# A change to a kernel

A Trainium2 kernel in Tile. Each change is traced through the code before it is run; then its result is given, and at the end why.

## The inputs

From the reference program:

~~~python
D_MODEL = 1024
BATCH = 1
SEQ = 512
DEPTH = 2
CTX_LEN = 256
GRID_W = 64
A_WIDTH = 512
A_GROUPS = 4
CHUNK = 128
B_HEADS = 8
B_QK_DIM = 64
B_V_DIM = 2 * B_QK_DIM
B_WIDTH = B_HEADS * B_V_DIM
QK_COLS = 2 * B_HEADS * B_QK_DIM
Q_BLOCK = 128
ROPE_THETA = 10000.0
C_WIDTH = 512
CONV_W = 3
N_BRANCH = 3
D_FF = 2816
EPS = 1e-6
A_U = 0
A_V = A_U + A_WIDTH
B_Q = A_V + A_WIDTH
B_K = B_Q + QK_COLS
B_V = B_K + QK_COLS
C_IN = B_V + B_WIDTH
GATE = C_IN + 3 * C_WIDTH
IN_COLS = GATE + N_BRANCH * D_MODEL
kernel_name = 'hybrid_sgu_diffattn_shortconv_dit'
_drawn_inputs = setup_inputs
def setup_inputs(seed: int = 0) -> dict:
    key = jax.random.key(seed)
    ks = jax.random.split(key, 32)
    D = D_MODEL
    def nrm(k, shape, scale):
        return jax.random.normal(k, shape, jnp.float32) * scale
    return {
        'x': nrm(ks[0], (BATCH, SEQ, D), 1.0),
        'c': nrm(ks[1], (BATCH, D), 1.0),
        'ctx': nrm(ks[2], (BATCH, CTX_LEN, D), 1.0),
        'c_ctx': nrm(ks[3], (D,), 1.0),
        'ada_w': nrm(ks[4], (DEPTH, D, 6 * D), 0.5 * D ** -0.5),
        'ada_b': nrm(ks[5], (DEPTH, 6 * D), 0.02),
        'norm1_g': 1.0 + nrm(ks[6], (DEPTH, D), 0.02),
        'norm2_g': 1.0 + nrm(ks[7], (DEPTH, D), 0.02),
        'w_in': nrm(ks[8], (DEPTH, D, IN_COLS), D ** -0.5),
        'sgu_ln_g': 1.0 + nrm(ks[9], (DEPTH, A_WIDTH), 0.02),
        'sgu_w': nrm(ks[10], (DEPTH, A_GROUPS, CHUNK, CHUNK), CHUNK ** -0.5),
        'sgu_b': 1.0 + nrm(ks[11], (DEPTH, A_GROUPS, CHUNK), 0.02),
        'q_norm_g': 1.0 + nrm(ks[12], (DEPTH, B_QK_DIM), 0.02),
        'k_norm_g': 1.0 + nrm(ks[13], (DEPTH, B_QK_DIM), 0.02),
        'lam_q1': nrm(ks[14], (DEPTH, B_QK_DIM), 0.1),
        'lam_k1': nrm(ks[15], (DEPTH, B_QK_DIM), 0.1),
        'lam_q2': nrm(ks[16], (DEPTH, B_QK_DIM), 0.1),
        'lam_k2': nrm(ks[17], (DEPTH, B_QK_DIM), 0.1),
        'subln_g': 1.0 + nrm(ks[18], (DEPTH, B_V_DIM), 0.02),
        'conv_w': nrm(ks[19], (DEPTH, CONV_W, C_WIDTH), CONV_W ** -0.5),
        'w_br_a': nrm(ks[20], (DEPTH, A_WIDTH, D), A_WIDTH ** -0.5),
        'w_br_b': nrm(ks[21], (DEPTH, B_WIDTH, D), B_WIDTH ** -0.5),
        'w_br_c': nrm(ks[22], (DEPTH, C_WIDTH, D), C_WIDTH ** -0.5),
        'w_out': nrm(ks[23], (DEPTH, D, D), D ** -0.5),
        'ffn_up': nrm(ks[24], (DEPTH, D, 2 * D_FF), D ** -0.5),
        'ffn_conv_w': nrm(ks[25], (DEPTH, CONV_W, 2 * D_FF), CONV_W ** -0.5),
        'ffn_conv_b': nrm(ks[26], (DEPTH, 2 * D_FF), 0.02),
        'ffn_down': nrm(ks[27], (DEPTH, D_FF, D), D_FF ** -0.5),
    }
def setup_inputs(seed=0):
    import zlib
    import numpy as np
    out = dict(_drawn_inputs(seed))
    spreads = {}
    factors = {'norm1_g': 4.613,
     'norm2_g': 17.838,
     'sgu_ln_g': 50.845,
     'sgu_b': 50.054,
     'q_norm_g': 32.15,
     'k_norm_g': 27.687,
     'lam_q1': 3.558,
     'lam_k1': 11.266,
     'lam_q2': 3.613,
     'lam_k2': 4.852,
     'subln_g': 200.0,
     'ffn_conv_b': 21.031}
    for name, (base, spread) in spreads.items():
        noise = np.random.default_rng([zlib.crc32(name.encode()), seed]).standard_normal(out[name].shape)
        drawn = base * np.exp(spread * noise) if base else spread * noise
        out[name] = __import__('jax').numpy.asarray(drawn.astype(out[name].dtype))
    for name, factor in factors.items():
        out[name] = (out[name] * factor).astype(out[name].dtype)
    return out
~~~

## The kernel

This version passes the check below. Parts that the changes do not touch are left out, as marked.

~~~python
import math
from contextlib import ExitStack
from itertools import islice
import numpy as np
import concourse.bass as bass
import concourse.tile as tile
from concourse import mybir
from concourse.masks import make_identity
F32 = mybir.dt.float32
F32R = mybir.dt.float32r
I32 = mybir.dt.int32
AF = mybir.ActivationFunctionType
ALU = mybir.AluOpType
AX = mybir.AxisListType
PSUM = bass.MemoryType.PSUM
DRAM = bass.MemoryType.DRAM
NL, NC, T, D = 512, 256, 768, 1024
NH, QD, VD = 8, 64, 128
FF = 2816
NFT = FF // 128
EPS = 1e-6
GROUPS = [(0, 8), (8, 16), (16, 22)]
C_U, C_VS, C_Q, C_K, C_V, C_C, C_G = 0, 512, 1024, 2048, 3072, 4096, 5632
PC_ADAB, PC_N1, PC_N2, PC_CW, PC_FW, PC_FB, PC_SUB, PC_LNG = 0, 48, 56, 64, 76, 208, 252, 253
PC_N = 257
RW_QG, RW_KG, RW_QS, RW_KS, RW_LAM, RW_N = 0, 64, 128, 192, 256, 512
N_HALF = 2 * (NH * 3 + 12 + 4 + 4 + 24 + 8 + 8 + 8 + 44 + 24)
N_ADA = 4 * 24
N_LAST = 3
N_VS = 2
def weave(*gens, tick=lambda: None):
    act = [[g, 0.0, float(tot)] for g, tot in gens]
    while act:
        act.sort(key=lambda e: e[1] / e[2])
        e = act[0]
        try:
            e[1] += next(e[0])
        except StopIteration:
            act.remove(e)
        tick()
class Stream:
    def __init__(self, nc, dram, pool, rbufs, sbufs):
        self.nc, self.dram, self.pool = nc, dram, pool
        self.rbufs, self.sbufs = rbufs, sbufs
        self.lo_eng, self.late = nc.vector, False
        self.keys, self.loaded, self.split, self.done, self.want = [], 0, 0, 0, 0
        self.raw, self.hl, self.pend = {}, {}, []
    def load_to(self, n):
        self.want = max(self.want, min(n, N_HALF))
        while self.loaded < min(self.want, self.done + self.rbufs):
            i = self.loaded
            t = self.pool.tile([128, 1024], F32, tag="wraw", bufs=self.rbufs, name="wraw")
            self.nc.sync.dma_start(t, self.dram[i])
            self.raw[i] = t
            self.loaded += 1
    def low(self, upto=N_HALF):
        while self.pend and self.pend[0][0] <= upto:
            i, raw, hi, lo = self.pend.pop(0)
            self.lo_eng.tensor_tensor(lo, raw, hi.bitcast(F32), ALU.subtract)
            self.done += 1
        self.load_to(0)
    def split_to(self, n):
        n = min(n, N_HALF)
        while self.split < n:
# ... lines 65 to 69 left out
            hi = self.pool.tile([128, 1024], F32R, tag="whi", bufs=self.sbufs, name="whi")
            lo = self.pool.tile([128, 1024], F32R, tag="wlo", bufs=self.sbufs, name="wlo")
            self.nc.scalar.copy(hi, raw)
            self.pend.append((i, raw, hi, lo))
            self.hl[i] = (hi, lo)
# ... lines 75 to 77 left out
    def take(self, *key, ahead=1):
        i = len(self.keys)
        self.keys.append(key)
        self.split_to(i + 1 + ahead)
        self.low(i)
        self.load_to(i + 1 + ahead + self.rbufs)
        return self.hl.pop(i)
    def ahead(self):
        i = len(self.keys) + 2
        self.split_to(i)
        self.load_to(i + self.rbufs)
class Raw:
    def __init__(self, nc, dram, pool, bufs):
        self.nc, self.dram, self.pool, self.bufs, self.limit = nc, dram, pool, bufs, 0
        self.keys, self.loaded, self.raw = [], 0, {}
    def load_to(self, n):
        while self.loaded < min(n, self.limit):
            i = self.loaded
            t = self.pool.tile([128, 1024], F32, tag="araw", bufs=self.bufs, name="araw")
            self.eng.dma_start(t, self.dram[i])
            self.raw[i] = t
            self.loaded += 1
    def start(self, pool, chunks, bufs, eng):
        self.eng = eng
        self.pool, self.bufs = pool, bufs
        self.limit = len(self.keys) + 4 * chunks
        self.load_to(len(self.keys) + min(bufs, 2))
    def take(self, *key):
        i = len(self.keys)
        self.keys.append(key)
        self.load_to(i + 1)
        return self.raw.pop(i)
class Net:
    def __init__(self, tc, d, out):
        self.tc, self.nc, self.d, self.out = tc, tc.nc, d, out
        self.later, self.pre, self.cp, self.defer = [], {}, {}, None
        self.bg = iter(())
        self.np = 0
        self.sq_eng = self.nc.vector
    def rsqrt(self, pool, v, n, tag):
        y = pool.tile([128, n], F32, tag=tag + "y", bufs=1, name="rsy")
        t = pool.tile([128, n], F32, tag=tag + "t", bufs=1, name="rst")
        nv = pool.tile([128, n], F32, tag=tag + "n", bufs=1, name="rsn")
        self.rsqrt_in(y, v, t, nv)
        return y
    def rsqrt_in(self, y, v, t, nv):
        for _ in self.rsqrt_ops(y, v, t, nv):
            pass
    def rsqrt_ops(self, y, v, t, nv):
        nc = self.nc
# ... lines 128 to 132 left out
        for _ in range(3):
# ... lines 134 to 139 left out
    def tick(self, n):
        for _ in islice(self.bg, n):
            pass
    def split(self, hi, lo, x):
        self.nc.scalar.copy(hi, x)
        self.nc.vector.tensor_tensor(lo, x, hi.bitcast(F32), ALU.subtract)
    def gemm(self, w, ks, xs, segs, pss, c0=0, first=True, last=True):
# ... lines 147 to 159 left out
    def fm(self, key, ks=None, xs=None, segs=None, w=None, c0=0, ahead=True):
        segs = segs or self.segs
        w = w or self.ws.take(*key)
        pss = [self.mm.tile([128, 512], F32, tag="mm", name="mm") for _ in segs]
        self.gemm(w, ks or list(range(8)), xs or self.h, segs, pss, c0)
        if ahead:
            self.ws.ahead()
            self.flush()
        return pss
    def flush(self):
        todo, self.later = self.later, []
        for f in todo:
            f()
    def ada_fin(self, cols, l, n):
        for s, c in enumerate(cols):
            self.nc.vector.tensor_tensor(self.mod[l][s][:, 4 * n:4 * n + 4], c,
                                         self.pc[l][:, PC_ADAB + 4 * n:PC_ADAB + 4 * n + 4], ALU.add)
    def ada_pe(self, l, n):
        nc = self.nc
        ps = self.ad.tile([128, 512], F32, tag="ad", name="ad")
# ... lines 180 to 188 left out
        rows = self.small.tile([2, 512], F32, tag="adarow", bufs=1, name="adarow")
        nc.scalar.copy(rows, ps[0:2, :])
        yield 1000
        def fin():
            pt = self.ad.tile([128, 512], F32, tag="ad", name="ad")
            for i in range(4):
                nc.tensor.transpose(pt[:, 2 * i:2 * i + 2], rows[:, i * 128:(i + 1) * 128], self.ident[0:2, 0:2])
            pv = pt[:, 0:8].rearrange("p (i s) -> p s i", s=2)
            self.ada_fin([pv[:, s, :] for s in range(2)], l, n)
        yield fin
    def ada_dve(self, l, n):
        nc = self.nc
        ns = 2 if l == 0 or n < 4 else 1
        acc = [self.ast.pool.tile([128, 512], F32, tag=f"aacc{s}", bufs=2, name="aacc") for s in range(ns)]
# ... lines 203 to 215 left out
        def fin():
            pt = self.ad.tile([128, 512], F32, tag="ad", name="ad")
            for s in range(ns):
                for i in range(4):
                    nc.tensor.matmul(pt[:, 4 * s + i:4 * s + i + 1], lhsT=acc[s][:, i * 128:(i + 1) * 128],
                                     rhs=self.ones[:, 0:1], start=True, stop=True)
            self.ada_fin([pt[:, 4 * s:4 * s + 4] for s in range(ns)], l, n)
        yield fin
    def ada_rows(self, pool):
        self.srow = pool.tile([128, 1024, 2], F32, tag="srow", bufs=1, name="srow")
        self.nc.gpsimd.dma_start(self.srow.rearrange("p k s -> p (k s)"), self.sscr[0:1, :].to_broadcast([128, 2048]))
        self.junk = lambda: pool.tile([128, 512], F32, tag="junk", bufs=1, name="junk")
    def ada_t(self, l, n):
        nc = self.nc
        ns = 2 if l == 0 or n < 4 else 1
        acc = self.small.tile([128, 3, 4], F32, tag="aacc", bufs=2, name="aacc")
# ... lines 232 to 259 left out
    def scales(self, l, which):
        ns = 2 if l == 0 or which == 0 else 1
        b0 = 24 * which
        return [(self.small.tile([128, 8], F32, tag=f"A{s}", bufs=2, name="acol"), self.mod[l][s][:, b0:b0 + 8])
                for s in range(ns)]
    def scales_set(self, sc, l, which, c0=0, c1=8):
        g = (PC_N1, PC_N2)[which]
        for s, (a, _) in enumerate(sc):
            self.nc.vector.scalar_tensor_tensor(a[:, c0:c1], self.mod[l][s][:, 24 * which + 8 + c0:24 * which + 8 + c1],
                                                1.0, self.pc[l][:, g + c0:g + c1], ALU.add, ALU.mult)
    def sq_acc(self, pool, k, x, o, m):
        nc = self.nc
        if k == 0:
            if o == 0:
                self.acc = pool.tile([128, T], F32, tag="nacc", bufs=1, name="nacc")
            nc.scalar.activation(self.acc[:, o:o + m], x, AF.Square)
        else:
            if self.defer is None:
                s = pool.tile([128, T], F32, tag="nsq", bufs=2, name="nsq")[:, :m]
            else:
                s = pool.tile([128, 256], F32, tag="nsb", bufs=2, name="nsb")[:, :m]
            nc.scalar.activation(s, x, AF.Square)
            add = lambda: self.sq_eng.tensor_tensor(self.acc[:, o:o + m], self.acc[:, o:o + m], s, ALU.add)
            if self.defer is None:
                add()
            else:
                self.defer.append(add)
    def norm_stat(self, o, m, bg=False):
        nc = self.nc
        nb = m // 128
        ps = self.ad.tile([128, 512], F32, tag="ad", name="st")
# ... lines 291 to 293 left out
        v = self.small.tile([128, nb], F32, tag=f"nv{nb}", bufs=2, name="nv")
        nc.vector.tensor_scalar(v, ps[:, 0:nb], 1.0 / D, EPS, ALU.mult, ALU.add)
        if not bg:
            return self.rsqrt(self.small, v, nb, f"n{nb}")
        y, t, nv = (self.small.tile([128, nb], F32, tag=f"n{nb}{c}", bufs=1, name="rs") for c in "ytn")
        self.bg = self.rsqrt_ops(y, v, t, nv)
        return y
    def norm_rows(self, dst, r, m):
        nc = self.nc
        ps = self.ad.tile([128, 512], F32, tag="ad", name="st")
        for b in range(m // 128):
            nc.tensor.matmul(ps[:, b * 128:(b + 1) * 128], lhsT=r[:, b:b + 1].to_broadcast([128, 128]),
                             rhs=self.ident, start=True, stop=True)
        nc.scalar.copy(dst, ps[:, :m])
    def norm_h(self):
        self.h = []
        for k in range(8):
            hh = self.slots.tile([128, T], F32R, tag=f"H{2 * k}", name="hh")
            hl = self.slots.tile([128, T], F32R, tag=f"H{2 * k + 1}", name="hl")
            self.h.append((hh, hl))
    def norm_apply(self, tmp, sc, xs, rb, seg, cut=8, pre=False):
        nc = self.nc
        o, m, s = seg
        a, b = sc[s]
        def scaled(k):
            t = tmp()[:, :m]
            nc.vector.scalar_tensor_tensor(t, xs[k], a[:, k:k + 1], rb, ALU.mult, ALU.mult)
            return t
# ... lines 322 to 334 left out
    def halves(self, pkeys, segs, evac):
        ws, pss = [], []
        def step(k, part, which=None):
            o = part[0]
            for i, key in enumerate(pkeys):
# ... lines 340 to 345 left out
                if j not in pss[i]:
                    pss[i][j] = self.mm.tile([128, 512], F32, tag="mm", name="mm")
                ps = pss[i][j] if j else pss[i][0][:, o:]
                self.gemm(ws[i], [k], self.h, [part], [ps], first=(k == 0), last=(k == 7))
        def finish(part, k0):
            n = len(pkeys)
            for i, key in enumerate(pkeys):
                for k in range(k0 if type(k0) is int else k0[i], 8):
                    step(k, part, i)
                evac(key, [pss[i][j] for j in sorted(pss[i])])
                if i < n - 1:
                    self.ws.split_to(len(self.ws.keys) + i + 1)
                    self.ws.load_to(len(self.ws.keys) + i + 1 + self.ws.rbufs)
        return step, finish
    def startup(self, xp, xt, load_x, pkeys, evac):
        nc = self.nc
        pa, pb = self.parts()
        self.ast.start(xp, 2, 7, nc.sync)
        for n in (1, 1, 2, 1, 2, 1):
            for _ in range(n):
# ... lines 366 to 368 left out
        rb = xp.tile([128, T], F32, tag="rb", bufs=1, name="rb")
        ada = self.ada_chunks(self.ada_pe, [(0, 2), (0, 0)])
        g3, g1 = (self.ada_chunks(f, [(0, n)]) for f, n in ((self.ada_dve, 3), (self.ada_pe, 1)))
        def two(*gs):
            for g in gs:
                next(g)
                next(g)
        k = 0
        for i in range(16):
# ... lines 378 to 398 left out
        tmp = lambda: xp.tile([128, T], F32, tag="nsq", bufs=2, name="nt")
# ... lines 400 to 402 left out
        for _ in ada:
# ... lines 404 to 430 left out
        for _ in g1:
# ... lines 432 to 447 left out
    def parts(self):
        return [(0, 512, 0), (512, 256, 1)] if len(self.segs) == 2 else [(0, 256, 0), (256, 256, 0)]
    def boundary(self, pool, l, which, xt, pkeys, segs, evac, tail, xb=None, tmpb=None):
        parts = self.parts()
        (ao, am, _), (bo, bm, _) = parts
# ... lines 453 to 455 left out
        tmp = lambda: pool.tile([128, T], F32, tag="nsq", bufs=2, name="nt")
        rb = pool.tile([128, T], F32, tag="rb", bufs=1, name="rb")
# ... lines 458 to 464 left out
        for i, w in enumerate(ws):
            ps = self.mm.tile([128, 512], F32, tag="mm", name="mm")
            self.gemm(w, ks, xs, [parts[0]], [ps])
            resid(m0 + i, parts[0], ps)
        for i, w in enumerate(ws):
            ps = self.mm.tile([128, 512], F32, tag="mm", name="mm")
# ... lines 471 to 488 left out
        for k in range(8):
# ... lines 490 to 502 left out
            if k < 7:
                next(ga)
            for f in self.defer:
                f()
# ... lines 507 to 522 left out
        if both:
            for k in range(8):
                next(gb)
                for i, lag in enumerate((0, 2, 4)):
                    if k >= lag:
# ... lines 528 to 531 left out
    def attn_load(self, l):
        nc = self.nc
        rl = self.slots.tile([128, T], F32, tag="A7", name="rl")
        nc.gpsimd.dma_start(rl[:, 0:RW_N], self.d["rows"][l:l + 1, :].to_broadcast([128, RW_N]))
        cs = self.slots.tile([128, T], F32, tag="B0", name="cs")[:, 0:512].rearrange("p (i b c) -> p i b c", i=2, b=4)
        nc.gpsimd.dma_start(cs, self.d["rope"])
        return rl, cs
    def attn_setup(self, l, pool, rl, cs):
        nc = self.nc
        row = rl[:, 0:RW_N]
        self.cosg = pool.tile([128, 2, 8, 64], F32, tag="cosg", name="cosg")
        self.sing = pool.tile([128, 2, 8, 64], F32, tag="sing", name="sing")
        self.gqk = pool.tile([128, 2, 64], F32, tag="gqk", name="gqk")
# ... lines 545 to 553 left out
    def attn_lam(self, l, pool, rl):
        nc = self.nc
        row = rl[:, 0:RW_N]
        lt = rl[:, 512:640].rearrange("p (i c) -> p i c", i=2)
        lam = row[:, RW_LAM:RW_LAM + 256].rearrange("p (i s c) -> p i s c", i=2, s=2)
        nc.vector.tensor_tensor(lt, lam[:, :, 0, :], lam[:, :, 1, :], ALU.mult)
        ls = pool.tile([128, 2], F32, tag="ls", name="ls")
        nc.vector.tensor_reduce(ls, lt, AX.X, ALU.add)
        nc.scalar.activation(ls, ls, AF.Exp)
        self.neglam = self.small.tile([128, 1], F32, tag="neglam", bufs=2, name="neglam")
        lam_init = 0.8 - 0.6 * math.exp(-0.3 * l)
        nc.vector.tensor_scalar(self.neglam, ls[:, 1:2], ls[:, 0:1], -lam_init, ALU.subtract, ALU.add)
    def qk_proj(self, l, h, pool, st):
# ... lines 567 to 569 left out
        zs = pool.tile([128, 2, 6, 128], F32, tag="zs", bufs=1, name="zs")
        ss = pool.tile([128, 3, 8], F32, tag="ss", bufs=1, name="ss")
        def stats(c):
            q0 = 0 if l == 0 or c < 2 else 1
            sq = pool.tile([128, 2, 256], F32, tag="rt", bufs=2, name="sq")
            nc.scalar.activation(sq[:, q0:], zs[:, q0:, 2 * c:2 * c + 2, :].rearrange("p q b c -> p q (b c)"), AF.Square)
            nc.vector.tensor_reduce(ss[:, c, 4 * q0:], sq[:, q0:].rearrange("p q (s c) -> p (q s) c", c=64), AX.X, ALU.add)
        for b in range(6 if l == 0 else 4):
            ps = self.mm.tile([128, 512], F32, tag="mm", name="mm")
# ... lines 579 to 588 left out
            if b == 5:
                self.ws.ahead()
            nc.scalar.copy(zs[:, :, b, :], ps[:, :256].rearrange("p (q c) -> p q c", q=2))
            if b % 2:
                stats(b // 2)
            yield 1300
        if l == 1:
            ps = self.mm.tile([128, 512], F32, tag="mm", name="mm")
# ... lines 597 to 606 left out
            kc = pool.tile([128, 2, 4, 64], F32, tag="ry", bufs=2, name="kc").rearrange("p q s c -> p (q s c)")[:, :256]
            nc.scalar.copy(kc, ps[:, :256])
            def kc_tr():
                pt = self.mm.tile([128, 512], F32, tag="mm", name="mmT")
                for b in range(2):
                    nc.tensor.transpose(pt[:, b * 128:(b + 1) * 128], kc[:, b * 128:(b + 1) * 128], self.ident)
                nc.scalar.copy(zs[:, 1, 4:6, :], pt[:, :256].rearrange("p (b c) -> p b c", b=2))
                stats(2)
            st["kc"] = kc_tr
            yield 1300
        st["zs"], st["ss"] = zs, ss
    def qk_norm(self, l, h, pool, st):
        nc = self.nc
        ssf = st["ss"].rearrange("p c s -> p (c s)")
        if l == 1:
            nc.vector.memset(ssf[:, 16:20], 1.0)
        nc.vector.tensor_scalar(ssf, ssf, 1.0 / QD, EPS, ALU.mult, ALU.add)
        st["r"] = self.rsqrt(pool, ssf, 24, "qk")
    def qk_rope(self, l, c, pool, st):
# ... lines 626 to 631 left out
        yt = pool.tile([128, 2, 4, 64], F32, tag="ry", bufs=2, name="ry")
        y = yt[:, q0:]
        if c < 2:
            t2 = pool.tile([128, 2, 4, 64], F32, tag="rt", bufs=2, name="rt")
            cg, sg = self.cosg[:, :, 4 * c:4 * c + 4, :], self.sing[:, :, 4 * c:4 * c + 4, :]
            nc.vector.tensor_tensor(t2[:, :, :, 0:32], zn[:, :, :, 32:64], sg[:, :, :, 0:32], ALU.mult)
            nc.vector.tensor_tensor(t2[:, :, :, 32:64], zn[:, :, :, 0:32], sg[:, :, :, 32:64], ALU.mult)
            nc.vector.tensor_tensor(y, zn, cg, ALU.mult)
            nc.vector.tensor_tensor(y, y, t2, ALU.add)
        else:
            nc.vector.tensor_tensor(y, zn, self.gqk[:, q0:].unsqueeze(2).to_broadcast([128, nq, 4, 64]), ALU.mult)
        return yt, q0
    def qk_hl(self, yt, q0, pool):
        nc = self.nc
        qs = None
        if q0 == 0:
            qs = pool.tile([128, 4, 128], F32R, tag="qs", bufs=2, name="qs")
            nc.scalar.copy(qs[:, :, 0:64], yt[:, 0])
            nc.vector.tensor_tensor(qs[:, :, 64:128], yt[:, 0], qs[:, :, 0:64].bitcast(F32), ALU.subtract)
        ks = pool.tile([128, 4, 128], F32R, tag="ks", bufs=2, name="ks")
        nc.scalar.copy(ks[:, :, 0:64], yt[:, 1])
        nc.vector.tensor_tensor(ks[:, :, 64:128], yt[:, 1], ks[:, :, 0:64].bitcast(F32), ALU.subtract)
        return qs, ks
    def qk_tr(self, l, h, pool, st):
        nc = self.nc
        qT = pool.tile([128, 2, 2, T], F32R, tag="qT", bufs=1, name="qT")
        kT = [self.slots.tile([128, T], F32R, tag=f"B{1 + a}", name="kT") for a in range(2)]
        y = self.qk_rope(l, 2, pool, st)
        yield 1500
        for c in range(3):
            qs, ks = st.pop(("rope", c))
            t0 = c * 256
            for v, src in enumerate((qs, ks)):
                if src is None:
                    continue
                pt = self.mm.tile([128, 512], F32R, tag="mm", name="mmT")
# ... lines 668 to 671 left out
                if v == 0:
                    nc.scalar.copy(qT[:, 0, :, t0:t0 + 256], pf.rearrange("p (a t) -> p a t", a=2))
                    for i, j in ((0, 64), (64, 0)):
                        nc.sync.dma_start(qT[i:i + 64, 1, :, t0:t0 + 256].bitcast(F32),
                                          qT[j:j + 64, 0, :, t0:t0 + 256].bitcast(F32))
                else:
                    for a in range(2):
                        nc.scalar.copy(kT[a][:, t0:t0 + 256], pf[:, 256 * a:256 * a + 256])
            if c == 0:
                st["rope", 2] = self.qk_hl(*y, pool)
            yield 1700
        st["q"], st["k"] = qT, kT
    def v_proj(self, l, h, pool, st):
        nc = self.nc
        w = self.ws.take("v", l, h)
        zv = self.slots.tile([128, T], F32, tag="B0", name="zv")
        for o, m, _ in ((0, 512, 0), (512, 256, 1)):
            ps = self.mm.tile([128, 512], F32, tag="mm", name="mm")
# ... lines 690 to 693 left out
            if o:
                self.ws.ahead()
            nc.scalar.copy(zv[:, o:o + m], ps[:, :m])
            yield 2.6 * m
        st["zv"] = zv
    def v_tr(self, l, h, pool, st):
        nc = self.nc
        zv = st["zv"]
        vh = pool.tile([128, 6, 128], F32R, tag="vh", bufs=1, name="vh")
        vl = pool.tile([128, 6, 128], F32R, tag="vl", bufs=1, name="vl")
        st["vh"], st["vl"] = vh, vl
        for b0, nb in ((0, 4), (4, 2)):
            pt = self.mm.tile([128, 512], F32, tag="mm", name="mmT")
            for b in range(nb):
                nc.tensor.transpose(pt[:, b * 128:(b + 1) * 128], zv[:, (b0 + b) * 128:(b0 + b + 1) * 128], self.ident)
            pv = pt[:, :nb * 128].rearrange("p (b e) -> p b e", b=nb)
            nc.scalar.copy(vh[:, b0:b0 + nb, :], pv)
            nc.vector.tensor_tensor(vl[:, b0:b0 + nb, :], pv, vh[:, b0:b0 + nb, :].bitcast(F32), ALU.subtract)
            yield 430
    def c_first(self, key, pss, segs):
        _, l, b, i = key
        nc = self.nc
        if b == 1:
            self.cp[i] = self.slots.tile([128, T], F32, tag=("A4", "A5")[i], name="cp")
        for (o, m, _), ps in zip(segs, pss):
            p = self.cp[i][:, o:o + m]
            if b == 1:
                nc.scalar.copy(p, ps[:, :m])
            else:
                nc.vector.tensor_tensor(p, p, ps[:, :m], ALU.mult)
    def c_fill(self, l, pool, scr):
        nc = self.nc
        segs = self.segs
        n = sum(s[1] for s in segs)
        pc = self.pc[l]
        def half(b, i, evac, kind="c", mid=None):
            w = self.ws.take(kind, l, b, i) if kind == "c" else self.ws.take(kind, l, i)
            for o, m, _ in segs:
                ps = self.mm.tile([128, 512], F32, tag="mm", name="mm")
                for q in range(4):
                    self.gemm(w, [2 * q, 2 * q + 1], self.h, ((o, m, 0),), (ps,), first=(q == 0), last=(q == 3))
                    if mid and q == 2:
                        mid((o, m, 0))
                    if q == 3:
                        if o == segs[-1][0]:
                            self.ws.ahead()
                        evac(o, m, ps)
                    yield 2.6 * m
        def mul(dst):
            def f(o, m, ps):
                nc.vector.tensor_tensor(dst[:, o:o + m], dst[:, o:o + m], ps[:, :m], ALU.mult)
            return f
        ps = self.cp
        def first(i):
            ps[i] = self.slots.tile([128, T], F32, tag="B7", name="cp")
            return half(1, i, lambda o, m, q: nc.scalar.copy(ps[i][:, o:o + m], q[:, :m]))
        for i in range(4):
            if i > 1:
                yield first(i)
            if i:
                yield half(2, i, mul(ps[i]))
            c = pool().tile([128, T], F32, tag="cc", bufs=1, name="cc")
            def conv(seg):
                self.conv(c, ps[i], [pc[:, PC_CW + 4 * j + i:PC_CW + 4 * j + i + 1] for j in range(3)], None, [seg])
            yield half(0, i, mul(c), mid=conv)
            nc.sync.dma_start(scr[i][:, :n], c[:, :n])
        self.vg = []
        for i in range(N_VS):
            v = self.slots.tile([128, T], F32, tag=("B0", "B7")[i], name="vg")
            self.vg.append(v)
            yield half(0, i, lambda o, m, q: nc.scalar.copy(v[:, o:o + m], q[:, :m]), "vs")
    def scores(self, pool, st, t0, k0, nk):
        nc = self.nc
        mn = self.small.tile([128, 2], F32, tag="mn", bufs=2, name="mn")
        col = t0 // 128 * 8 + st["h"]
        sm = self.sm0[:, col:col + 1], self.small.tile([128, 1], F32, tag="sm", bufs=2, name="sm")
        p, ss = [], []
        for a in range(2):
            if a == 0 or nk > 512:
                s = self.sp.tile([128, 1024], F32, tag="S", name="S")
            c0 = a * nk if nk <= 512 else 0
            for v in range(2):
                for o in range(0, nk, 512):
                    m = min(512, nk - o)
                    nc.tensor.matmul(s[:, c0 + o:c0 + o + m], lhsT=st["q"][:, v, a, t0:t0 + 128],
                                     rhs=st["k"][a][:, k0 + o:k0 + o + m], start=(v == 0), stop=(v == 1))
            ss.append(s[:, c0:c0 + nk])
        if nk <= 256:
            nc.vector.tensor_reduce(mn, s[:, :2 * nk].rearrange("p (a k) -> p a k", a=2), AX.X, ALU.min)
        for a in range(2):
            if nk > 256:
                nc.vector.tensor_reduce(mn[:, a:a + 1], ss[a], AX.X, ALU.min)
            if self.np % 3 < 2:
                pa = self.slots.tile([128, T], F32, tag=f"B{3 + 2 * (self.np % 3) + a}", name="pa")
            else:
                pa = pool.tile([128, T], F32, tag=f"p{a}", bufs=1, name="pa")
            nc.scalar.activation(pa[:, :nk], ss[a], AF.Exp, bias=mn[:, a:a + 1], scale=-1.0,
                                 accum_out=sm[a])
            p.append(pa)
        self.np += 1
        return p, sm, nk
    def combine(self, p, sm, nk):
        nc = self.nc
        rc = self.small.tile([128, 1], F32, tag="rc", bufs=2, name="rc")
        nc.vector.reciprocal(rc, sm[1])
        c1 = self.small.tile([128, 1], F32, tag="c1", bufs=2, name="c1")
        nc.vector.scalar_tensor_tensor(c1, sm[0], self.neglam, rc, ALU.mult, ALU.mult)
        nc.vector.scalar_tensor_tensor(p[1][:, :nk], p[1][:, :nk], c1, p[0][:, :nk], ALU.mult, ALU.add)
        return p[1]
    def to_at(self, st, a, nk, j, pool):
        nc = self.nc
        if j == 0:
            st["ah"] = pool.tile([128, 6, 256], F32R, tag="ah", bufs=1, name="ah")
            st["al"] = pool.tile([128, 6, 256], F32R, tag="al", bufs=1, name="al")
        for b0 in range(0, nk // 128, 4):
            nb = min(4, nk // 128 - b0)
            pt = self.mm.tile([128, 512], F32, tag="mm", name="mmT")
# ... lines 811 to 814 left out
            dl = st["al"][:, b0:b0 + nb, j * 128:j * 128 + 128]
            nc.scalar.copy(dh, pv)
            nc.vector.tensor_tensor(dl, pv, dh.bitcast(F32), ALU.subtract)
    def av(self, st, kt0, nkt, yb, t0):
        nc = self.nc
        po = self.mm.tile([128, 512], F32, tag="mm", name="mmT")
        for i in range(nkt):
            vh, vl = st["vh"][:, kt0 + i, :], st["vl"][:, kt0 + i, :]
            nc.tensor.matmul(po[:, :256], lhsT=vh, rhs=st["ah"][:, i, :], start=(i == 0), stop=False)
            nc.tensor.matmul(po[:, :256], lhsT=vh, rhs=st["al"][:, i, :], start=False, stop=False)
            nc.tensor.matmul(po[:, :256], lhsT=vl, rhs=st["ah"][:, i, :], start=False, stop=(i == nkt - 1))
        nc.scalar.copy(yb[:, t0:t0 + 256], po[:, :256])
    def attn(self, l, h, pool, st):
        yb = self.slots.tile([128, T], F32, tag=f"A{h}", name="yb")
# ... lines 829 to 835 left out
        for i in range(n + 4):
# ... lines 837 to 850 left out
            yield left
    @staticmethod
    def attn_costs(l):
        return [1500] * 4 + [2500] * 4 if l else [2000] * 10
    def subln(self, l, pool):
        nc = self.nc
        segs = self.segs
# ... lines 858 to 860 left out
        zsel = pool.tile([128, T], F32R, tag="yk", name="zsel")
        nc.vector.memset(zsel.bitcast(F32)[:, 0:256], 0.0)
        nc.vector.memset(zsel.bitcast(F32)[:, 127:128], 1.0)
        def square(h):
            q = self.slots.tile([128, T], F32, tag=("B6", "B1")[h % 2], name="ssq")
            nc.scalar.activation(q[:, :n], self.yb[h][:, :n], AF.Square)
            hi = pool.tile([128, T], F32R, tag="yk", name="sqh")
            lo = pool.tile([128, T], F32R, tag="yk", name="sql")
            self.split(hi[:, :n], lo[:, :n], q[:, :n])
            sq[h] = hi, lo
# ... lines 871 to 873 left out
        pss = [self.ad.tile([128, 512], F32, tag="ad", name="ssum") for _ in segs]
# ... lines 875 to 882 left out
        v = pool.tile([128, T], F32, tag="yk", name="srs")
        for (o, m, _), ps in zip(segs, pss):
            nc.vector.tensor_scalar(v[0:8, o:o + m], ps[0:8, :m], 1.0 / VD, None, ALU.mult)
        yield 1500
        pt = self.ad.tile([128, 512], F32, tag="ad", name="ssum")
        for b in range(nb):
            nc.tensor.transpose(pt[:, b * 8:b * 8 + 8], v[0:8, b * 128:(b + 1) * 128], self.ident[0:8, 0:8])
        v2 = pool.tile([128, T], F32, tag="yk", name="srs")
        vv, w, t, nv = (v2[:, 64 * i:64 * i + 8 * nb] for i in range(4))
        y = pool.tile([128, T], F32, tag="yk", name="sry")[:, :n].rearrange("p (b c) -> p b c", c=128)
# ... lines 893 to 900 left out
        rr = self.slots.tile([128, T], F32R, tag="B7", name="rr")
        for o, m, _ in segs:
            pt = self.ad.tile([128, 512], F32, tag="ad", name="ssum")
            for b in range(m // 128):
                nc.tensor.transpose(pt[:, b * 128:(b + 1) * 128], y[:, o // 128 + b, :], self.ident)
            nc.scalar.copy(rr[:, o:o + m], pt[:, :m])
            nc.vector.tensor_tensor(rr[32:40, o:o + m], pt[32:40, :m], rr[32:40, o:o + m].bitcast(F32), ALU.subtract)
        self.rr = rr
    def subln_apply(self):
        nc = self.nc
        for h in range(8):
            sel = self.sel2[:, h:h + 1].to_broadcast([128, 128])
            for o, m, _ in self.segs:
                ps = self.mm.tile([128, 512], F32, tag="mm", name="mm")
                nc.tensor.matmul(ps[:, :m], lhsT=sel, rhs=self.rr[:, o:o + m], start=True, stop=True)
                nc.vector.scalar_tensor_tensor(self.yb[h][:, o:o + m], self.yb[h][:, o:o + m], self.subg,
                                               ps[:, :m], ALU.mult, ALU.mult)
            yield 15000
    def conv(self, dst, src, w, bias, segs, srcs=None):
        nc = self.nc
        for i, (o, m, _) in enumerate(segs):
            s = src[:, o:o + m] if srcs is None else srcs[i][:, :m]
            if bias is None:
                nc.scalar.activation(dst[:, o:o + m], s, AF.Identity, scale=w[1])
            else:
                nc.scalar.activation(dst[:, o:o + m], s, AF.Identity, scale=w[1], bias=bias)
            nc.vector.scalar_tensor_tensor(dst[:, o + 1:o + m], s[:, :m - 1], w[0], dst[:, o + 1:o + m],
                                           ALU.mult, ALU.add)
            nc.vector.scalar_tensor_tensor(dst[:, o:o + m - 1], s[:, 1:], w[2], dst[:, o:o + m - 1],
                                           ALU.mult, ALU.add)
    def load_c(self, l, pool, scr):
# ... lines 932 to 934 left out
        def load(i):
            c = self.slots.tile([128, T], F32, tag=("B0", "B2", "B3", "B0")[i], name="cl")
            self.nc.gpsimd.dma_start(c[:, :n], scr[i][:, :n])
            cl.append(c)
        for i in range(3):
            load(i)
        yield 1000
        for i in range(4):
            c = cl[i]
            yh = pool.tile([128, T], F32R, tag="yk", name="yh")
            yl = pool.tile([128, T], F32R, tag="yk", name="yl")
# ... lines 946 to 950 left out
    def branch_a(self, l, pool):
        nc = self.nc
        segs = self.segs
# ... lines 954 to 956 left out
        wst = pool.tile([128, 4, 128], F32, tag="wst", name="wst")
        nc.gpsimd.dma_start(wst, self.d["wst"][l])
        bb = pool.tile([128, 4, 128], F32, tag="bb", name="bb")
# ... lines 960 to 963 left out
        for i in range(N_VS, 4):
            pv = self.fm(("vs", l, i))
            v = self.slots.tile([128, T], F32, tag=f"B{i}", name="vg")
# ... lines 967 to 970 left out
        vt = pool.tile([128, 6, 512], F32, tag="vt", name="vt")
        mv = pool.tile([128, 6, 2], F32, tag="mv", name="mv")
        self.ya = []
        us = {}
        def ugate(g):
            pu = self.fm(("u", l, g))
            u = self.slots.tile([128, T], F32, tag=("B4", "B5")[g % 2], name="ug")
            for (o, m, _), ps in zip(segs, pu):
                nc.scalar.activation(u[:, o:o + m], ps[:, :m], AF.Gelu_apprx_tanh)
            us[g] = u
        ugate(0)
        yield 7800
        for b in range(nb):
            pt = self.mm.tile([128, 512], F32, tag="mm", name="mm")
            for i in range(4):
                nc.tensor.transpose(pt[:, i * 128:(i + 1) * 128], vg[i][:, b * 128:(b + 1) * 128], self.ident)
            nc.scalar.copy(vt[:, b, :], pt)
            st6 = pool.tile([128, 6], F32, tag="st6", bufs=2, name="st6")
            nc.vector.bn_stats(st6, vt[:, b, :])
            nc.vector.bn_aggr(mv[:, b, :], st6)
        ve = pool.tile([128, nb], F32, tag="ve", name="ve")
# ... lines 992 to 997 left out
        for g in range(4):
            mx = self.slots.tile([128, T], F32, tag=("B6", "B1")[g % 2], name="mx")
            lng = pc[:, PC_LNG + g:PC_LNG + g + 1]
            for o, m, _ in segs:
                ps = self.mm.tile([128, 512], F32, tag="mm", name="mm")
# ... lines 1003 to 1010 left out
            yh = pool.tile([128, T], F32R, tag="yk", name="yh")
            yl = pool.tile([128, T], F32R, tag="yk", name="yl")
            self.split(yh[:, :n], yl[:, :n], mx[:, :n])
            self.ya.append((yh, yl))
            if g == 0:
                lc = self.load_c(l, pool, self.cscr)
                next(lc)
            if g + 2 < 4:
                ugate(g + 2)
                yield 7800
        for _ in lc:
            pass
        yield 1300
    def gate(self, l, b, j, pool):
        nc = self.nc
        pg = self.fm(("g", l, b, j))
        s = pool.tile([128, T], F32, tag="t1", bufs=2, name="sg")
        for (o, m, _), ps in zip(self.segs, pg):
            nc.scalar.activation(s[:, o:o + m], ps[:, :m], AF.Sigmoid)
        return s
    def merge_ac(self, l, pool):
        nc = self.nc
        segs = self.segs
        n = sum(s[1] for s in segs)
        self.mp = []
        for j in range(8):
            sa = self.gate(l, 0, j, pool)
            yield 7800
            sc = self.gate(l, 2, j, pool)
            yield 7800
            w = self.ws.take("wac", l, j)
            pa = self.fm(None, ks=[0, 1, 2, 3], xs=self.ya, w=w, c0=0)
            mp = self.slots.tile([128, T], F32, tag=f"B{j}", name="mp")
# ... lines 1044 to 1051 left out
    def merge_b(self, l, pool):
        nc = self.nc
        segs = self.segs
        n = sum(s[1] for s in segs)
        ybs = []
        for h in range(8):
            yh = pool.tile([128, T], F32R, tag="yk", name="ybh")
            yl = pool.tile([128, T], F32R, tag="yk", name="ybl")
# ... lines 1060 to 1062 left out
        for j in range(8):
            sb = self.gate(l, 1, j, pool)
            yield 7800
            pb = self.fm(("wb", l, j), xs=ybs)
# ... lines 1067 to 1069 left out
            mh = self.slots.tile([128, T], F32R, tag=f"A{j}", name="mh")
            ml = self.slots.tile([128, T], F32R, tag=f"B{j}", name="ml")
            self.split(mh[:, :n], ml[:, :n], sb[:, :n])
            self.m.append((mh, ml))
            yield 7800
    def residual(self, dst, x, ps, g, j, seg):
        _, m, s = seg
        self.nc.vector.scalar_tensor_tensor(dst, ps[:, :m], self.mod[self.l][s][:, g + j:g + j + 1], x,
                                            ALU.mult, ALU.add)
    def w_out(self, l, pool, xt):
        def resid(j, p, ps):
            x = xt[j][:, p[0]:p[0] + p[1]]
            self.residual(x, x, ps, 16, j, p)
            self.sq_acc(pool, j, x, *p[:2])
        for j in range(8 - N_LAST):
            po = self.fm(("wo", l, j), xs=self.m)
            for s, ps in zip(self.segs, po):
                resid(j, s, ps)
        return [("wo", l, j) for j in range(8 - N_LAST, 8)], list(range(8)), self.m, resid
    def up(self, pool, l, v, j, pu):
        pc = self.pc[l]
        c = pool.tile([128, T], F32, tag=f"c{v}", bufs=2, name="cv")
        f = NFT * v + j
        self.conv(c, None, [pc[:, PC_FW + 44 * q + f:PC_FW + 44 * q + f + 1] for q in range(3)],
                  pc[:, PC_FB + f:PC_FB + f + 1], self.segs, pu)
        return c
    def ffn(self, l, pool, resid):
        nc = self.nc
        segs = self.segs
        n = sum(s[1] for s in segs)
        pc = self.pc[l]
        for gi, (j0, j1) in enumerate(GROUPS):
            act = []
            for j in range(j0, j1):
                cs = []
                for v in range(2):
                    c = self.pre.pop((v, j), None)
                    early = c is not None
                    if not early:
                        c = self.up(pool, l, v, j, self.fm(("up", l, v, j)))
                    cs.append(c)
                    if v == 0:
                        self.later.append(lambda c=c: nc.scalar.activation(c[:, :n], c[:, :n], AF.Silu))
                        yield 50 if early else 7800
                def glu(cs=cs, i=j - j0):
                    nc.gpsimd.tensor_tensor(cs[1][:, :n], cs[1][:, :n], cs[0][:, :n], ALU.mult)
                    ah = self.slots.tile([128, T], F32R, tag=f"A{i}", name="ah")
                    al = self.slots.tile([128, T], F32R, tag=f"B{i}", name="al")
                    self.split(ah[:, :n], al[:, :n], cs[1][:, :n])
                    act.append((ah, al))
# ... lines 1120 to 1126 left out
            for w in ws:
                pds.append([self.mm.tile([128, 512], F32, tag="mm", name="mm") for _ in segs])
# ... lines 1129 to 1141 left out
    def run(self):
        tc, nc, d = self.tc, self.nc, self.d
        S_FULL, S_LAT = ((0, 512, 0), (512, 256, 1)), ((0, 512, 0),)
        def psum_all():
            es = ExitStack()
            self.ad = es.enter_context(tc.tile_pool(name="ad", bufs=2, space=PSUM))
            self.mm = es.enter_context(tc.tile_pool(name="mm", bufs=6, space=PSUM))
            return es
        def run(g):
            for _ in g:
                pass
        with tc.tile_pool(name="const", bufs=1) as const, tc.tile_pool(name="w", bufs=1) as wp, \
                tc.tile_pool(name="slots", bufs=1) as slots, tc.tile_pool(name="scr", bufs=1, space=DRAM) as scr:
            self.slots, self.small = slots, const
            cc = const.tile([128, 8, 2], F32, name="cc")
            nc.scalar.dma_start(cc, d["cc"])
            self.silu = const.tile([128, 8, 2], F32, name="silu")
            nc.scalar.activation(self.silu, cc, AF.Silu)
            self.sscr = scr.tile([1, 2048], F32, name="sscr")
# ... lines 1161 to 1163 left out
            self.ident = const.tile([128, 128], F32, name="ident")
            make_identity(nc, self.ident)
            self.identr = const.tile([128, 128], F32R, name="identr")
            nc.scalar.copy(self.identr, self.ident)
            self.sel2 = const.tile([128, 8], F32R, name="sel2")
            nc.vector.tensor_tensor(self.sel2, self.ident[:, 0:8], self.ident[:, 32:40], ALU.add)
            self.ones = const.tile([128, 128], F32, name="ones")
            nc.vector.memset(self.ones, 1.0)
            self.pc, self.mod = [], []
            for l in range(2):
                t = const.tile([128, PC_N], F32, name=f"pc{l}")
                nc.scalar.dma_start(t, d["pcol"][l])
                self.pc.append(t)
                self.mod.append([const.tile([128, 48], F32, name=f"mod{l}{s}") for s in range(2)])
            xscr = scr.tile([8, 128, NL], F32, name="xscr")
            cscr = self.cscr = scr.tile([4, 128, T], F32, name="cscr")
            self.yb = [None] * 8
            self.sm0 = const.tile([128, 48], F32, name="sm0")
            xpool = tc.tile_pool(name="x0", bufs=1)
# ... lines 1183 to 1185 left out
            def load_x():
                t = xp.tile([128, T], F32, tag=f"x{len(xt)}", name="x")
                nc.sync.dma_start(t, d["xT"][len(xt)])
                xt.append(t)
# ... lines 1190 to 1195 left out
            for l in range(2):
# ... lines 1197 to 1199 left out
                if l:
                    gb = self.boundary(xp, l, 0, xt, ckeys(l), segs, lambda key, pss: self.c_first(key, pss, S_LAT), self.tail, xb,
                                       lambda: ap.tile([128, 512], F32, tag="rt", bufs=2, name="nt"))
# ... lines 1203 to 1207 left out
                with tc.tile_pool(name="attn", bufs=1) as ap, tc.tile_pool(name="pmm", bufs=4, space=PSUM) as self.mm, \
                        tc.tile_pool(name="ps", bufs=2, space=PSUM) as self.sp:
# ... lines 1210 to 1212 left out
                    def fill(count):
                        while count:
                            g = next(cgen, None)
                            if g is None:
                                return
                            yield from g
                            count -= 1
# ... lines 1220 to 1239 left out
                    def turn(h):
                        weave((self.qk_tr(l, h, ap, st[h]), 6800), (fill(1), chalf), tick=tick)
                        run(self.v_tr(l, h, ap, st[h]))
# ... lines 1243 to 1263 left out
                self.subg = const.tile([128, 1], F32, tag="subg", bufs=1, name="subg")
                nc.vector.tensor_scalar(self.subg, self.pc[l][:, PC_SUB:PC_SUB + 1], 1.0 - lam_init, None, ALU.mult)
                with tc.tile_pool(name="yk", bufs=16) as yk:
                    class PP:
                        def __init__(self, tmp):
                            self.tmp = tmp
                        def tile(self, shape, dt, tag=None, bufs=None, name=None):
                            if tag == "yk":
                                return yk.tile(shape, dt, tag=tag, name=name)
                            return self.tmp.tile(shape, dt, tag=tag, bufs=bufs or 1, name=name)
                    with tc.tile_pool(name="tmpa", bufs=1) as tmp:
                        pp = PP(tmp)
                        weave((self.branch_a(l, pp), 62000 - 7800 * N_VS), (self.subln(l, pp), 20000))
                    with tc.tile_pool(name="tmpb", bufs=1) as tmp:
                        pp = PP(tmp)
                        def merge():
                            yield from self.merge_ac(l, pp)
                            yield from self.merge_b(l, pp)
# ... lines 1282 to 1284 left out
                xpool = tc.tile_pool(name=f"x{l + 1}", bufs=1)
# ... lines 1286 to 1288 left out
                for k in range(8):
                    t = xp.tile([128, T], F32, tag=f"x{k}", name="x")
# ... lines 1291 to 1293 left out
                with tc.tile_pool(name="ff", bufs=1) as fp:
                    def evac(key, pss):
                        self.pre[key[2:]] = self.up(fp, l, *key[2:], pss)
                    self.boundary(xp, l, 1, xt, [("up", l, 0, 0), ("up", l, 1, 0), ("up", l, 0, 1)], self.segs, evac, tail)
                    xb = []
                    def resid(mt, s, ps, last, l=l):
                        o, m, _ = s
                        x = y = xt[mt][:, o:o + m]
                        if last and l == 0 and o:
                            if not xb:
                                for tag in ("A6", "B6", "B7"):
                                    t = slots.tile([128, T], F32, tag=tag, name="xb")
# ... lines 1306 to 1322 left out
def build(nc, shapes):
    d = {n: nc.dram_tensor(n, s, F32, kind="ExternalInput").ap() for n, s in shapes.items()}
    out = nc.dram_tensor("outT", (8, 128, NL), F32, kind="ExternalOutput").ap()
    with tile.TileContext(nc) as tc:
        net = Net(tc, d, out)
        with tc.manual_schedule():
            net.run()
    return net
SHAPES = {
# ... lines 1332 to 1334 left out
def d_perm():
    return np.array([a * 32 + s * 16 + f for s in range(2) for a in range(2) for f in range(16)])
def rope_tables():
    tok = np.arange(NL)
    pos = np.stack([tok // 64, tok % 64], 1).astype(np.float32)
    inv = (np.float32(10000.0) ** (-np.arange(16, dtype=np.float32) / np.float32(16))).astype(np.float32)
    ang = (pos[:, :, None] * inv).reshape(NL, 32).astype(np.float64)
    cos, sin = np.cos(ang).astype(np.float32), np.sin(ang).astype(np.float32)
    c = np.concatenate([cos, cos], 1)
    s = np.concatenate([-sin, sin], 1)
    t = np.stack([c, s], 0).reshape(2, 4, 128, 64)
    return np.ascontiguousarray(t.transpose(2, 0, 1, 3))
def ktile(a):
    k, n = a.shape[0] // 128, a.shape[1]
    return a.reshape(k, 128, n).transpose(1, 0, 2).reshape(128, k * n)
# ... lines 1350 to 1385 left out
def cols(a):
    return a.reshape(-1, 128).T
# ... lines 1388 to 1418 left out
def kernel(**inputs):
    import concourse.bacc as bacc
    from concourse.bass_utils import run_bass_kernel_spmd
    x = {n: np.asarray(a) for n, a in inputs.items()}
    nc = bacc.Bacc("TRN2", target_bir_lowering=False, num_devices=1)
    net = build(nc, SHAPES)
    r = run_bass_kernel_spmd(nc, [layout(x, net)], core_ids=[0])
    o = r.results[0]["outT"]
    return np.ascontiguousarray(o.reshape(D, NL).T).reshape(1, NL, D)
~~~

## The check

Each version is built for the chip and then run in the instruction-level simulator with its race detector on. The run must end, and the outputs must be finite and agree with the reference within bounds. A version can fail by a data race, a semaphore race, a deadlock, NaN or inf, wrong values, a read of memory that it has not written, or a refusal by the build. The simulator fills memory that was never written with NaN and refuses most reads of bytes that still belong to an earlier tile. Tile gives a tile its slot at its first write; tiles of one tag take their slots in the order in which the code first writes them, while other ready work may be reordered; a deadlock over slots is found when the kernel is built.

## Change 1, to the kernel above

~~~diff
--- before.py
+++ after.py
@@ -111,7 +111,7 @@
     def __init__(self, tc, d, out):
         self.tc, self.nc, self.d, self.out = tc, tc.nc, d, out
         self.later, self.pre, self.cp, self.defer = [], {}, {}, None
-        self.bg = iter(())
+        self.bg = self.convs = iter(())
         self.np = 0
         self.sq_eng = self.nc.vector
     def rsqrt(self, pool, v, n, tag):
@@ -752,11 +752,22 @@
                 yield first(i)
             if i:
                 yield half(2, i, mul(ps[i]))
-            c = pool().tile([128, T], F32, tag="cc", bufs=1, name="cc")
-            def conv(seg):
+            g = self.slots.tile([128, T], F32, tag="A6" if i < 3 else "B0", name="cg")
+            def conv(c, seg, g=g, i=i):
+                o, m, _ = seg
                 self.conv(c, ps[i], [pc[:, PC_CW + 4 * j + i:PC_CW + 4 * j + i + 1] for j in range(3)], None, [seg])
-            yield half(0, i, mul(c), mid=conv)
-            nc.sync.dma_start(scr[i][:, :n], c[:, :n])
+                nc.vector.tensor_tensor(c[:, o:o + m], c[:, o:o + m], g[:, o:o + m], ALU.mult)
+                if seg is segs[-1]:
+                    nc.sync.dma_start(scr[i][:, :n], c[:, :n])
+            def convs(conv=conv):
+                c = pool().tile([128, T], F32, tag="cc", bufs=1, name="cc")
+                for seg in segs:
+                    yield conv(c, seg)
+            yield half(0, i, lambda o, m, q: nc.scalar.copy(g[:, o:o + m], q[:, :m]))
+            self.convs = convs()
+            if i == 3:
+                for _ in self.convs:
+                    pass
         self.vg = []
         for i in range(N_VS):
             v = self.slots.tile([128, T], F32, tag=("B0", "B7")[i], name="vg")
@@ -848,6 +859,8 @@
                 sc[i] = self.scores(pool, st, *seq[i])
             if 0 <= i - 1 < n:
                 am[i - 1] = self.combine(*sc.pop(i - 1))
+            if i in (1, 2):
+                next(self.convs, None)
             yield left
     @staticmethod
     def attn_costs(l):
~~~

### Trace

1. The diff, hunk by hunk.
 - `Net.__init__`: `self.convs` starts as the same empty iterator as `self.bg`.
 - `c_fill`: a new tile `g` of `[128, T]` F32 in `slots`, tag `A6` for i = 0, 1, 2 and `B0` for i = 3. `half(0, i)` now only copies its PSUM tile into `g`. The conv, the multiply by `g` and the DMA to `scr[i]` move into a generator `convs`, kept in `self.convs`. The first write of tile `cc` moves with them. For i = 3 it is drained at once.
 - `attn`: at trips i = 1 and i = 2, `next(self.convs, None)`.

2. Legality of the new operands. `nc.scalar.copy(g[:, o:o + m], q[:, :m])` is ScalarE reading PSUM and writing fp32 SBUF, like the copy in `first`. The multiply `c * g` on VectorE has two SBUF inputs, both from partition 0, so both start in one quadrant. `seg is segs[-1]` compares members of one tuple, so the DMA is issued exactly once, after the last segment's multiply. These close.

3. Could a closure see the wrong object? `conv` binds `g=g, i=i` and `convs` binds `conv=conv`. The lambda for `half` reads `g` late, but `fill` runs `yield from g` to its end before calling `next(cgen)` again, so `g` is still the current tile. `ps` is the dict `self.cp`; `ps[2]` stays under key 2 when key 3 is added. The values are the intended ones.

4. Order of the halves, by hand. Tiles cp[0] and cp[1] come from `c_first`, and `if i:` skips `half(2, 0)`.
 - H0 = half(0,0); H1 = half(2,1); H2 = half(0,1).
 - H3 = first(2); H4 = half(2,2); H5 = half(0,2).
 - H6 = first(3); H7 = half(2,3); H8 = half(0,3).
 - H9 and H10 are the two `vs` halves.
 The statement `self.convs = convs()` follows a `yield`, so it runs when the generator is resumed for the following half. Thus convs(0) is stored on fetching H1, convs(1) on fetching H3, convs(2) on fetching H6, and convs(3) is drained on fetching H9.

5. Are any convs lost by overwriting? `turn(h)` fetches one half per head through `fill(1)`. Between the fetches of H1 and H3, and of H3 and H6, at least one `attn` pass is expected, offering two `next` calls. Layer 0 has two segments and needs two; layer 1 has one. `for i in range(n + 4)` reaches trips 1 and 2. The generator ends after its last `yield`, but the body of that segment has already run by then, so nothing is lost. The caller lines of `fill` outside `turn` are left out, so this rests on the turns alone.

6. Tile `g` in A6. `attn` allocates `yb` under `A{h}`, so A6 belongs to `yb[6]` from head 6. With H0 in turn 0, H2 falls in turn 2 and H5 in turn 5. g(0) is read in attn(1) and g(1) in attn(3). g(2) is read in attn(6) trips 1 and 2; the exact trip of `yb[6]`'s first write lies in left-out lines, but it follows `av`, which needs a combined and transposed probability tile. The margin is narrow yet not visibly broken. cp[0] in A4 and cp[1] in A5 are last read in attn(1) and attn(3), before heads 4 and 5 write there.

7. Tile `g` in B0 for i = 3. B0 also holds `zv` per head, whose last use is `v_tr`. Eight turns take H0 to H7, leaving H8, H9 and H10 for after turn 7, hence after `v_tr(7)`. H9 writes `vg` into B0, and the drain of convs(3) precedes `yield half(0, 0, ..., "vs")`, so every read of g(3) is emitted before B0's next writer. That use closes under this count.

8. B7, shared by cp[2] and cp[3]: `ps[i] = self.slots.tile([128, T], F32, tag="B7", name="cp")`, in a pool opened with `bufs=1`. There is one slot. Is every read of cp[2] emitted before cp[3]'s first write? Before the change, `half(0, 2, mul(c), mid=conv)` read cp[2] inside H5, ahead of H6. Now the readers sit in convs(2). On fetching H6 the generator stores `self.convs = convs()` and, without any `next` on it, continues to i = 3 and reaches `yield first(3)`.

9. Following H6. `turn(h)` runs `weave((self.qk_tr(...), 6800), (fill(1), chalf), tick=tick)`. `weave` loops `while act`, so H6 runs to its end, including `evac` at `q == 3`: `nc.scalar.copy(ps[i][:, o:o + m], q[:, :m])` with i = 3. That is cp[3]'s first write and asks for the B7 slot. No attention trip is in this weave's two generators; what `tick` does is left out. The conv of i = 2 comes only at trips 1 and 2 of a later `attn`.

10. What that wait means. The slot is freed when cp[2]'s last accessor is done. Those accessors are `nc.scalar.activation(dst[:, o:o + m], s, AF.Identity, scale=w[1])` and two VectorE instructions that read the same `src`. The activation stands behind the cp[3] copy on the ScalarE queue, and the Trainium skill's PSUM page states that ScalarE's queue is strict FIFO. The kernel is under `tc.manual_schedule()`. So the copy waits for an activation that cannot start before the copy: a cycle on one queue.

11. Could another placement of H6 avoid this? It would need H6 woven with an `attn` whose trips 1 and 2 come before the first evac. The A6 choice needs conv(2) before `yb[6]` is written, so H6 must be fetched by head 6 at the latest, and up to then the printed fetcher is `fill(1)` in `turn`. If turn 0 carried no fill, H6 would move to turn 7, still in a turn, and g(2) would then also meet `yb[6]` in A6. Left-out fills could shift the count, but the printed lines point to H6 within a turn.

12. Weighing. Closures, operands, segments and the B0 use hold, and A6 is narrow. The B7 reuse is the fault met first: cp[3] asks for the single slot while cp[2] still has readers to come, and the first of those readers, the activation, stands later on the same in-order engine. The dependency is tracked, so no race or stale read is expected; the build should find the slot cycle. The forecast is a deadlock, with the remaining doubt in the left-out fill calls.

Verdict before the run: it deadlocks (chance of passing: 14 in 100).

### Result

The version deadlocked.

~~~text
DeadlockException: Deadlock detected!
Tile cp_4238 (needed by I-4300, InstTensorCopy from kernel.py::749) is waiting for a slot of tag 'B7' of pool 'slots' (bufs=1); all of that tag's slots are held by cp_2282.
Tile mmT_4350 (needed by I-4351, InstMatmult from kernel.py::708) is waiting for a slot of tag 'mm' of pool 'pmm' (bufs=4); all of that tag's slots are held by mmT_4308, mmT_4316, mm_4239, mm_4301.
If the tiles on a line above must be live at the same time, raise bufs= for their tag or give some of them another tag.
  line 1437, in kernel: net = build(nc, SHAPES)
  line 1339, in build: with tile.TileContext(nc) as tc:
~~~

## Trying a fix

Steps 8 to 10 found this: cp_4238 is cp[3], written by I-4300 in `first(3)`, and cp_2282 is cp[2], holding B7's single slot for the reads in `convs` of i = 2. Those reads must precede `first(3)`. Draining there needs no further slot and keeps the first two convs deferred.

~~~diff
--- before.py
+++ after.py
@@ -766,5 +766,5 @@
             yield half(0, i, lambda o, m, q: nc.scalar.copy(g[:, o:o + m], q[:, :m]))
             self.convs = convs()
-            if i == 3:
+            if i > 1:
                 for _ in self.convs:
                     pass
~~~

On fetching H6 the drain now issues every read of cp[2] before `first(3)` asks for B7, so the slot can be released. The reads of g(2) in A6 also move ahead of attn(6) and `yb[6]`. No tile or byte is added. The doubt left is hidden behind the first fault: whether left-out fills let H8 write B0 before `v_tr(7)` reads it, or replace an unfinished `convs` of i = 0 or 1. That weighs little under the printed count. Chance of passing: 79 in 100.

The patched version deadlocked.

~~~text
DeadlockException: Deadlock detected!
Tile cg_5545 (needed by I-5607, InstTensorCopy from kernel.py::766) is waiting for a slot of tag 'B0' of pool 'slots' (bufs=1); all of that tag's slots are held by zv_5398.
Tile mmT_5657 (needed by I-5658, InstMatmult from kernel.py::708) is waiting for a slot of tag 'mm' of pool 'pmm' (bufs=4); all of that tag's slots are held by mmT_5615, mmT_5623, mm_5546, mm_5608.
If the tiles on a line above must be live at the same time, raise bufs= for their tag or give some of them another tag.
  line 1437, in kernel: net = build(nc, SHAPES)
  line 1339, in build: with tile.TileContext(nc) as tc:
~~~

### A second try, on top of the first

The first fault is gone: I-5607 writes the next colliding tile, cg_5545, in half(0, 3), which step 7 put after turn 7. B0's one slot is held by zv_5398, whose reader is line 708 in `v_tr`. The waiting mmT_5657 shows `v_tr` following that half, so H8 runs in a turn's weave before `run(self.v_tr(...))`; one half likely precedes turn 0. The added tag "B0" for i = 3 set this off. A7 would tie the drain to head 7's `yb`. Since i = 3 was never deferred, the earlier form, conv at `mid` and multiply from PSUM, supplies the result without a gate tile. The same early half puts g(0) into A6, which layer 1's `xb` also uses; A1 has no printed owner then until `yb[1]`.

~~~diff
--- before.py
+++ after.py
@@ -753,5 +753,10 @@
             if i:
                 yield half(2, i, mul(ps[i]))
-            g = self.slots.tile([128, T], F32, tag="A6" if i < 3 else "B0", name="cg")
+            if i == 3:
+                c = pool().tile([128, T], F32, tag="cc", bufs=1, name="cc")
+                yield half(0, i, mul(c), mid=lambda seg: self.conv(c, ps[i], [pc[:, PC_CW + 4 * j + i:PC_CW + 4 * j + i + 1] for j in range(3)], None, [seg]))
+                nc.sync.dma_start(scr[i][:, :n], c[:, :n])
+                break
+            g = self.slots.tile([128, T], F32, tag=("A1", "A6", "A6")[i], name="cg")
             def conv(c, seg, g=g, i=i):
                 o, m, _ = seg
~~~

H8 no longer asks for B0, and it reads cp[3] and writes `cc` as the passing kernel did, so `zv` keeps its slot until `v_tr`. The `break` leads on to the `vs` halves. With H1 in turn 0, g(0) is read in attn(0), before `yb[1]` takes A1; g(1) and g(2) leave A6 before `yb[6]`. The doubt left is an unprinted user of A1, or a different placement of the halves in layer 1. Chance of passing: 77 in 100.

The patched version passed the check.

The run confirms the three edits of the two tries together (the patched version was not run on a chip); no run shows that A1 was needed, and that edit guesses at left-out lines. "A1 has no printed owner then" omits that `ffn` puts `ah` in `A{i}`. The patch cures both faults but orders more than needed: the conv of i = 2 is no longer issued inside an attention pass, and for i = 3 the multiply reads PSUM again.

## Why change 1 failed

One rule decides both faults: a one-slot tag passes on only after the old tile's last reader, so that reader may not itself have to wait for the waiting writer. For B7, `mid=conv` protected the lines before the change: it read cp[2] inside half(0, 2), before `first(3)`.

For B0, half(0, 3) wrote no B0 tile before the change. Its product went to `cc`, and the first `vg` tile took B0 one half later. The gate tile asked for B0 one half sooner, inside the weave, while `v_tr` after the weave had still to read `zv`. That reader is on TensorE, not behind the copy on one queue; the message's second line closes the cycle. The transpose needs an `mm` slot, and the four are held by tiles of the half and of `qk_tr`, which `nc.scalar.copy` empties: the waiting copy into `cg` itself and copies behind it on ScalarE.

On a chip. The build stops while the instructions are being ordered, so no program exists and nothing reaches a chip.

The trace in hindsight. The forecast was right, for the right cause: step 8 found that convs(2) is stored only on the resumption that reaches `yield first(3)`, and step 9 followed it to the copy that the message blames.

Steps 5 to 7 and 11 rest on left-out fill calls. The second run contradicts step 7's "leaving H8, H9 and H10 for after turn 7": H8 ran in a turn's weave, before that turn's `v_tr`. The B0 use that step 7 closed and step 12 counted as holding was therefore a second deadlock, hidden by the first. Step 6 counts its turns from the same placement of H0 in turn 0, so its turn numbers are in doubt too. The run places H8 at least one turn earlier than step 7 counted; a half fetched before turn 0 would explain it, but the lines that would show it are left out.

To carry over. When a consumer is deferred into a generator, check when that generator is actually stored: code after a `yield` runs only at the next fetch. Then check its reads against the first write of the next tile of a one-slot tag. Reads emitted before that write are safe from this cycle; reads emitted after it deadlock when they, or the slots that they need, wait on work behind that write. Where a new tile borrows such a tag, do not let its safety rest on a count of fetches that left-out lines can shift.
